# A change to a kernel

A Trainium2 kernel in Tile for eight cores. Each change is traced through the code before it is run; then its result is given, and at the end why.

## The reference

~~~python
import jax, jax.numpy as jnp
from jax import lax
import numpy as np
D_MODEL = 1024
BATCH = 1
SEQ = 1024
DEPTH = 1
N_META = 16
HEAD_DIM = 64
MIX_WIDTH = D_MODEL
W_A = MIX_WIDTH // 2
W_B = MIX_WIDTH - W_A
N_HEADS_A = W_A // HEAD_DIM
N_HEADS_B = W_B // HEAD_DIM
CONV_A_WIDTH = 3
CONV_B_WIDTH = 31
IN_PROJ_WIDTH = 3 * W_A + 2 * W_B
D_FF = ((8 * D_MODEL // 3 + 255) // 256) * 256
RMS_EPS = 1e-6
LN_EPS = 1e-5
kernel_name = "hybrid_shortconv_conformer_block"
def rms_norm(x, g):
    xf = x.astype(jnp.float32)
    y = xf * lax.rsqrt(jnp.mean(xf * xf, axis=-1, keepdims=True) + RMS_EPS)
    return (y * g.astype(jnp.float32)).astype(x.dtype)
def layer_norm(x, g, b):
    xf = x.astype(jnp.float32)
    mu = jnp.mean(xf, axis=-1, keepdims=True)
    var = jnp.mean(jnp.square(xf - mu), axis=-1, keepdims=True)
    y = (xf - mu) * lax.rsqrt(var + LN_EPS)
    return (y * g.astype(jnp.float32) + b.astype(jnp.float32)).astype(x.dtype)
def causal_depthwise_conv(u, w):
    k = w.shape[0]
    return lax.conv_general_dilated(
        u, w[:, None, :].astype(u.dtype),
        window_strides=(1,), padding=[(k - 1, 0)],
        dimension_numbers=("NWC", "WIO", "NWC"),
        feature_group_count=u.shape[-1])
def mixer(xn, w_in, conv_a_w, conv_b_w, conv_b_bias, ln_b_gain, ln_b_bias, w_out):
    h = jnp.einsum("btd,de->bte", xn, w_in)
    b_gate, c_gate, h_a, glu_val, glu_gate = jnp.split(
        h, [W_A, 2 * W_A, 3 * W_A, 3 * W_A + W_B], axis=-1)
    y_a = b_gate * causal_depthwise_conv(c_gate * h_a, conv_a_w)
    g = glu_val * jax.nn.sigmoid(glu_gate)
    z = causal_depthwise_conv(g, conv_b_w) + conv_b_bias.astype(g.dtype)
    y_b = jax.nn.silu(layer_norm(z, ln_b_gain, ln_b_bias))
    y = jnp.concatenate([y_a, y_b], axis=-1)
    return jnp.einsum("bte,ed->btd", y, w_out)
def swiglu(xn, w_gate, w_up, w_down):
    a = jnp.einsum("btd,df->btf", xn, w_gate)
    u = jnp.einsum("btd,df->btf", xn, w_up)
    return jnp.einsum("btf,fd->btd", jax.nn.silu(a) * u, w_down)
def setup_float32(seed: int = 0) -> dict:
    key = jax.random.key(0)
    ks = jax.random.split(key, 20)
    f32 = jnp.float32
    def nrm(k, shape, scale):
        return jax.random.normal(k, shape, f32) * scale
    def gain(k, n):
        return jnp.ones((DEPTH, n), f32) + 0.05 * jax.random.normal(k, (DEPTH, n), f32)
    return {
        "x": jax.random.normal(ks[0], (BATCH, SEQ, D_MODEL), f32),
        "meta_tokens": nrm(ks[1], (N_META, D_MODEL), 1.0),
        "pre_mix_norm": gain(ks[2], D_MODEL),
        "w_in": nrm(ks[3], (DEPTH, D_MODEL, IN_PROJ_WIDTH), D_MODEL ** -0.5),
        "conv_a_w": nrm(ks[4], (DEPTH, CONV_A_WIDTH, W_A), CONV_A_WIDTH ** -0.5),
        "conv_b_w": nrm(ks[5], (DEPTH, CONV_B_WIDTH, W_B), CONV_B_WIDTH ** -0.5),
        "conv_b_bias": nrm(ks[6], (DEPTH, W_B), 0.02),
        "ln_b_gain": gain(ks[7], W_B),
        "ln_b_bias": nrm(ks[8], (DEPTH, W_B), 0.02),
        "w_out": nrm(ks[9], (DEPTH, MIX_WIDTH, D_MODEL), MIX_WIDTH ** -0.5),
        "post_mix_norm": gain(ks[10], D_MODEL),
        "pre_ffn_norm": gain(ks[11], D_MODEL),
        "w_gate": nrm(ks[12], (DEPTH, D_MODEL, D_FF), D_MODEL ** -0.5),
        "w_up": nrm(ks[13], (DEPTH, D_MODEL, D_FF), D_MODEL ** -0.5),
        "w_down": nrm(ks[14], (DEPTH, D_FF, D_MODEL), D_FF ** -0.5),
        "post_ffn_norm": gain(ks[15], D_MODEL),
    }
def reference_float32(x, meta_tokens, pre_mix_norm, w_in, conv_a_w, conv_b_w, conv_b_bias,
              ln_b_gain, ln_b_bias, w_out, post_mix_norm, pre_ffn_norm,
              w_gate, w_up, w_down, post_ffn_norm):
    b = x.shape[0]
    meta = jnp.broadcast_to(meta_tokens[None].astype(x.dtype), (b, N_META, x.shape[-1]))
    h = jnp.concatenate([meta, x], axis=1)
    for l in range(DEPTH):
        mix = mixer(rms_norm(h, pre_mix_norm[l]), w_in[l], conv_a_w[l], conv_b_w[l],
                    conv_b_bias[l], ln_b_gain[l], ln_b_bias[l], w_out[l])
        h = h + rms_norm(mix, post_mix_norm[l])
        ff = swiglu(rms_norm(h, pre_ffn_norm[l]), w_gate[l], w_up[l], w_down[l])
        h = h + rms_norm(ff, post_ffn_norm[l])
    return h[:, N_META:, :]
_drawn_inputs = setup_float32
def setup_float32(seed=0):
    import zlib
    import numpy as np
    out = dict(_drawn_inputs(seed))
    spreads = {}
    factors = {'conv_b_bias': 3.372, 'ln_b_bias': 6.503}
    for name, (base, spread) in spreads.items():
        noise = np.random.default_rng([zlib.crc32(name.encode()), seed]).standard_normal(out[name].shape)
        drawn = base * np.exp(spread * noise) if base else spread * noise
        out[name] = __import__('jax').numpy.asarray(drawn.astype(out[name].dtype))
    for name, factor in factors.items():
        out[name] = (out[name] * factor).astype(out[name].dtype)
    return out
def setup_inputs():
    return {k: jnp.asarray(v).astype(jnp.bfloat16) for k, v in setup_float32(0).items()}
def reference(**inputs):
    out = reference_float32(**{k: v.astype(jnp.float32) for k, v in inputs.items()})
    return jax.tree.map(lambda v: v.astype(jnp.bfloat16), out)
~~~

## The kernel

This version passes the check below.

~~~python
import ml_dtypes
import numpy as np
import concourse.bass as bass
from concourse import mybir
from concourse.libnrt import logical_to_physical_core_id
from concourse.replica_groups import get_dma_mask_from_physical
BF = mybir.dt.bfloat16
F32 = mybir.dt.float32
I32 = mybir.dt.int32
ACT = mybir.ActivationFunctionType
ALU = mybir.AluOpType
RSQRT = ACT.Abs_reciprocal_sqrt
POOL = mybir.EngineType.Pool
SP = mybir.EngineType.SP
ACTE = mybir.EngineType.Activation
D = 1024
TOK = 128
META = 16
HALO = 32
NT = TOK + HALO
DFF = 1408
KT = D // 128
FT = DFF // 128
RMS_EPS = 1e-6
LN_EPS = 1e-5
ARMS = 256
def input_shard_spec():
    return {
        "w_gate": (None, None, "hbm"),
        "w_up": (None, None, "hbm"),
        "w_down": (None, "hbm", None),
    }
def core_of(arm, rank):
    logical = arm.logical - arm.logical % 8 + rank
    me = int(arm) % 128
    phys = logical_to_physical_core_id(logical, arm.node_id_4)
    return phys % 8, get_dma_mask_from_physical(me, phys)
def constants():
    p = np.arange(128)[:, None]
    ident = (p == np.arange(128)[None]).astype(np.float32)
    sel = np.zeros((128, 2, 34), np.float32)
    for pi in range(2):
        for m in range(32):
            k = 30 - (m - pi)
            if 0 <= k <= 30:
                sel[k, pi, m] = 0.5
        sel[31, pi, 32] = 1.0
        sel[32, pi, 33] = 1.0
    return np.concatenate([ident, sel.reshape(128, 68), np.zeros((128, 60))], axis=1).astype(ml_dtypes.bfloat16)
def kernel(tc, ins, outs):
    nc = tc.nc
    V, S, G, T = nc.vector, nc.scalar, nc.gpsimd, nc.tensor
    with (
        tc.manual_schedule(),
        tc.sbuf_pool(name="const", bufs=1) as cp,
        tc.sbuf_pool(name="wts", bufs=1) as wp,
        tc.sbuf_pool(name="act", bufs=1) as ap,
        tc.sbuf_pool(name="work", bufs=3) as kp,
        tc.sbuf_pool(name="tiny", bufs=4) as tp,
        tc.psum_pool(name="psum", bufs=8) as pp,
    ):
        def psum(shape, dt=F32):
            return pp.tile(shape, dt, tag="ps", name="ps")
        const_t = nc.inline_tensor(constants(), name="const_bf")
        cst = cp.tile([128, 256], BF, name="cst")
        ident = cst[:, 0:128]
        sel = cst[0:33, 128:196].rearrange("k (a m) -> k a m", a=2)
        made = cp.tile([128, 192], BF, name="made")
        ident2, blk = made[:, 0:64], made[:, 64:192]
        cmb = cp.tile([128, 256], F32, name="cmb")
        w_in = wp.tile([128, 5, KT, 512], BF, name="w_in", tag="early")
        w_in_src = ins["w_in"][0].rearrange("(k p) (s e) -> p s k e", p=128, s=5)
        w_out = wp.tile([128, KT, D], BF, name="w_out")
        w_out_src = ins["w_out"][0].rearrange("(k p) d -> p k d", p=128)
        w_g = wp.tile([128, KT, DFF], BF, name="w_g")
        w_u = wp.tile([128, KT, DFF], BF, name="w_u")
        gsrc = ins["w_gate"][0].rearrange("(k p) f -> p k f", p=128)
        usrc = ins["w_up"][0].rearrange("(k p) f -> p k f", p=128)
        xt = ap.tile([128, D], BF, name="xt")
        xhm = ap.tile([HALO, D], BF, name="xhm")
        V.memset(xhm[:], 0.0)
        x2 = ins["x"][0]
        ones = cp.tile([128, 128], BF, name="ones")
        V.memset(ones[:], 1.0)
        V.memset(blk, 0.0)
        for h in range(2):
            V.memset(blk[h * 64:(h + 1) * 64, h * 64:(h + 1) * 64], 1.0 / 512)
        for arm in tc.SwitchCoreId([SP], n=ARMS):
            r = arm.logical % 8
            nc.sync.dma_start(out=xt[:], in_=x2[r * TOK:(r + 1) * TOK, :])
        nc.sync.dma_start(out=w_in[:, 4, 0:2], in_=w_in_src[:, 4, 0:2])
        for arm in tc.SwitchCoreId([SP], n=ARMS):
            r = arm.logical % 8
            h = (r * TOK + (D - HALO)) % D
            if r:
                nc.sync.dma_start(out=xhm[:], in_=x2[h:h + HALO, :])
            else:
                nc.sync.dma_start(out=xhm[HALO - META:, :], in_=ins["meta_tokens"][:, :])
        eps = cp.tile([128, 2], F32, name="eps")
        V.memset(eps[:, 0:1], RMS_EPS)
        V.memset(eps[:, 1:2], LN_EPS)
        junk_a = cp.tile([128, 8], F32, name="junk_a")
        tables = []
        def act_table(fn):
            tables.append(fn)
            S.activation(junk_a[:, len(tables) - 1:len(tables)], eps[:, 0:1], fn)
        act_table(RSQRT)
        S.dma_start(out=cst[:], in_=const_t[:, :])
        prm = cp.tile([4, 512], BF, name="prm")
        S.dma_start(out=prm[3:4, :], in_=ins["ln_b_bias"][0:1, :])
        hg = [ap.tile([128, 512], BF, name=f"hg{o}") for o in range(2)]
        wbn = cp.tile([33, 512], BF, name="wbn")
        gns = cp.tile([8, 128], BF, name="gns")
        G.dma_start(out=gns[:], in_=ins["pre_mix_norm"][0].rearrange("(k p) -> k p", p=128))
        G.dma_start(out=wbn[0:31, :], in_=ins["conv_b_w"][0])
        G.dma_start(out=wbn[31:32, :], in_=ins["conv_b_bias"][0:1, :])
        G.dma_start(out=wbn[32:33, :], in_=ins["ln_b_gain"][0:1, :])
        G.dma_start(out=prm[0:3, :], in_=ins["conv_a_w"][0])
        gpm, gpr = [cp.tile([128, 512], BF, name=nm) for nm in ("gpm", "gpr")]
        for t, nm in ((gpm, "post_mix_norm"), (gpr, "pre_ffn_norm")):
            V.memset(t[:], 0.0)
            for h in range(2):
                G.dma_start(out=t[h * 64:(h + 1) * 64:32, :],
                            in_=ins[nm][0:1, h * 512:(h + 1) * 512].broadcast_to([2, 512]))
        for lo, hi in ((2, 4), (4, 8)):
            nc.sync.dma_start(out=w_in[:, 4, lo:hi], in_=w_in_src[:, 4, lo:hi])
        for s in (3, 1, 2, 0):
            for c in (slice(0, 256), slice(256, 512)):
                nc.sync.dma_start(out=w_in[:, s, :, c], in_=w_in_src[:, s, :, c])
        def halves(name, src, parts=2):
            t = cp.tile([128, D // parts], BF, name=name)
            for h in range(parts):
                n = 128 // parts
                nc.sync.dma_start(
                    out=t[h * n:(h + 1) * n, :],
                    in_=src[0:1, h * (D // parts):(h + 1) * (D // parts)].broadcast_to([n, D // parts]))
            return t
        for lo, hi in ((0, 4), (4, 6), (6, 8)):
            nc.sync.dma_start(out=w_out[:, lo:hi], in_=w_out_src[:, lo:hi])
        def ffn_loads(*cols):
            for lo, hi in cols:
                for w, src in ((w_g, gsrc), (w_u, usrc)):
                    for k in range(0, KT, 2):
                        nc.sync.dma_start(out=w[:, k:k + 2, lo:hi], in_=src[:, k:k + 2, lo:hi])
        ffn_loads((0, 256), (256, 512))
        ss0 = cp.tile([128, 4], F32, name="ss0")
        V.memset(ss0[:], 1.0)
        def keep_warm(n):
            warm = psum([128, 128])
            for _ in range(n):
                T.matmul(warm[:], ones[:], ones[:], start=True, stop=True)
        keep_warm(32)
        xn = ap.tile([128, D], BF, name="xn")
        junk1 = kp.tile([128, D], BF, tag="junk", name="junk", bufs=1)
        S.activation(junk1[:, 0:640], xt[:, 0:640], ACT.Square, accum_out=ss0[:, 0:1])
        V.scalar_tensor_tensor(out=xn[:, 0:384], in0=xt[:, 640:1024], scalar=1.0, in1=xt[:, 640:1024],
                               op0=ALU.mult, op1=ALU.mult, accum_out=ss0[:, 1:2])
        V.tensor_scalar(out=ss0[:, 2:3], in0=ss0[:, 1:2], scalar1=1.0 / D, scalar2=RMS_EPS,
                        op0=ALU.mult, op1=ALU.add)
        rs0 = cp.tile([128, 2], F32, name="rs0")
        gcol_ps = psum([128, 8])
        T.matmul(gcol_ps[:], gns[:], ident[0:8, 0:8], start=True, stop=True)
        keep_warm(1)
        gcol = cp.tile([128, 8], F32, name="gcol")
        S.activation(rs0[:, 0:1], ss0[:, 0:1], RSQRT, scale=1.0 / D, bias=ss0[:, 2:3])
        xhn = ap.tile([HALO, D], BF, name="xhn")
        for h in range(2):
            cs_ = slice(h * 512, (h + 1) * 512)
            V.tensor_scalar(out=xn[:, cs_], in0=xt[:, cs_], scalar1=rs0[:, 0:1], scalar2=None, op0=ALU.mult)
        V.tensor_copy(out=gcol[:], in_=gcol_ps[:])
        V.tensor_add(ident2, ident[:, 0:64], ident[:, 64:128])
        junk1 = kp.tile([128, D], BF, tag="junk", name="junk", bufs=1)
        S.activation(junk1[0:HALO, :], xhm[:], ACT.Square, accum_out=ss0[0:HALO, 3:4])
        S.activation(rs0[0:HALO, 1:2], ss0[0:HALO, 3:4], RSQRT, scale=1.0 / D, bias=eps[0:HALO, 0:1])
        xT = ap.tile([128, KT, NT], BF, name="xT")
        tps, tph = [psum([128, 2, 128]) for _ in range(4)], psum([128, KT, HALO])
        for k in range(KT):
            T.matmul(tps[k // 2][:, k % 2, :], xn[:, k * 128:(k + 1) * 128], ident, start=True, stop=True)
        for k in (0, 4):
            V.tensor_tensor(out=xT[:, k:k + 2, HALO:], in0=tps[k // 2][:],
                            in1=gcol[:, k:k + 2].unsqueeze(2).broadcast_to([128, 2, 128]), op=ALU.mult)
        for k in (2, 3, 6, 7):
            S.activation(xT[:, k, HALO:], tps[k // 2][:, k % 2, :], ACT.Copy, scale=gcol[:, k:k + 1])
        V.tensor_scalar(out=xhn[:], in0=xhm[:], scalar1=rs0[0:HALO, 1:2], scalar2=None,
                        op0=ALU.mult)
        tap = psum([128, 8, 34])
        def halo_T():
            for k in range(KT):
                T.matmul(tph[:, k, :], xhn[:, k * 128:(k + 1) * 128], ident[0:HALO, 0:HALO], start=True, stop=True)
            V.tensor_tensor(out=xT[:, :, 0:HALO], in0=tph[:], in1=gcol[:].unsqueeze(2).broadcast_to([128, KT, HALO]),
                            op=ALU.mult)
        toe = wp.tile([128, 8, 16, 2, 64], BF, name="toe", tag="toe")
        def build_toe(g, eng):
            eng.tensor_tensor(
                out=toe[:, g].rearrange("p j o (c d) -> p (j o) c d", d=2),
                in0=wt2[:, g].unsqueeze(2).broadcast_to([128, 32, 32, 2]),
                in1=ident2.rearrange("p (c d) -> p c d", d=2).unsqueeze(1).broadcast_to([128, 32, 32, 2]),
                op=ALU.mult,
            )
        def in_proj(sec, g, off):
            ps = psum([128, NT])
            for k in range(KT):
                T.matmul(ps[:, off:], w_in[:, sec, k, g * 128:(g + 1) * 128], xT[:, k, off:],
                         start=(k == 0), stop=(k == KT - 1))
            return ps
        gg = ap.tile([128, 8, NT // 2], BF, name="gg")
        gates = [psum([128, NT]) for _ in range(4)]
        pps = psum([128, 4, 4])
        pcol = cp.tile([128, 4, 4], F32, name="pcol")
        def gate(k, c, stop=False):
            for g in range(4):
                T.matmul(gates[g][:, c], w_in[:, 4, k, g * 128:(g + 1) * 128], xT[:, k, c],
                         start=(k == 0 and not stop), stop=stop)
        wt2 = cp.tile([128, 8, 32, 2], BF, name="wt2")
        zbias = cp.tile([128, 8], F32, name="zbias")
        lng = cp.tile([128, 8, 2], BF, name="lng")
        gd = cp.tile([128, 2, 8, 64], BF, name="gd")
        def taps():
            for pi in range(2):
                for g in range(8):
                    T.matmul(tap[pi * 64:(pi + 1) * 64, g, :], wbn[:, g * 64:(g + 1) * 64], sel[:, pi, :],
                             start=True, stop=True)
            S.copy(out=wt2[:], in_=tap[:, :, 0:32].unsqueeze(3).broadcast_to([128, 8, 32, 2]))
            S.copy(out=zbias[:].unsqueeze(2), in_=tap[:, :, 32:33])
            S.copy(out=lng[:], in_=tap[:, :, 33:34].broadcast_to([128, 8, 2]))
            for g in range(4):
                T.matmul(pps[:, g, :], prm[:, g * 128:(g + 1) * 128], ident[0:4, 0:4], start=True, stop=True)
            S.copy(out=pcol[:], in_=pps[:])
            act_table(ACT.Tanh)
        for k in range(4):
            gate(k, slice(HALO, NT))
        halo_T()
        taps()
        gate(4, slice(HALO, NT))
        gate(4, slice(0, HALO))
        for k in range(5, KT):
            gate(k, slice(0, NT))
        for k in range(3, -1, -1):
            gate(k, slice(0, HALO), k == 0)
        build_toe(6, G)
        build_toe(7, G)
        for h in range(2):
            G.tensor_copy(out=cmb[:, h * 64:(h + 1) * 64], in_=ident2)
        for a in range(4):
            r = slice(a * 32, (a + 1) * 32)
            G.tensor_copy(out=cmb[r, 128:256].rearrange("p (b c) -> p b c", b=4),
                          in_=ident[r, r].unsqueeze(1).broadcast_to([32, 4, 32]))
        xr = [ap.tile([128, 512], BF, name=f"xr{o}") for o in range(2)]
        xg = [ap.tile([128, 512], F32, name=f"xg{o}") for o in range(2)]
        gmr = ap.tile([128, 512], F32, name="gmr")
        for o in range(2):
            for h in range(2):
                G.tensor_copy(out=xr[o][h * 64:(h + 1) * 64, :],
                              in_=xt[o * 64:(o + 1) * 64, h * 512:(h + 1) * 512])
        th = []
        for g in range(4):
            t = ap.tile([128, NT], BF, name=f"th{g}")
            S.activation(t[:], gates[g][:], ACT.Tanh, scale=0.5)
            th.append(t)
        act_table(RSQRT)
        def glu_b(g):
            ps = in_proj(3, g, 0)
            for hh in range(2):
                rows = slice(hh * 64, (hh + 1) * 64)
                for p in range(2):
                    V.scalar_tensor_tensor(
                        out=gg[p * 64:(p + 1) * 64, 2 * g + hh, :],
                        in0=th[g][rows, p::2], scalar=1.0, in1=ps[rows, p::2],
                        op0=ALU.add, op1=ALU.mult)
        build_toe(0, V)
        build_toe(1, V)
        build_toe(2, V)
        for g in range(4):
            glu_b(g)
        build_toe(3, V)
        build_toe(4, V)
        cs = []
        A0 = HALO - 2
        for g in range(4):
            pc = in_proj(1, g, A0)
            t = ap.tile([128, NT], BF, name=f"cs{g}")
            S.copy(out=t[:, A0:], in_=pc[:, A0:])
            cs.append(t)
        z = ap.tile([128, 8, 64], BF, name="z")
        zq = ap.tile([128, 8, 64], BF, name="zq")
        NB = HALO // 2
        def conv(q):
            for g in ((0, 1, 2, 3) if q == 0 else (6, 7, 4, 5)):
                pz = psum([128, 64])
                for j in range(16):
                    T.matmul(pz[:], toe[:, g, j].rearrange("p o c -> p (o c)"),
                             gg[:, g, NB - j:NB - j + 64], start=(j == 0), stop=(j == 15))
                S.activation(z[:, g, :], pz[:], ACT.Identity, bias=zbias[:, g:g + 1])
        conv(0)
        build_toe(5, V)
        S.activation(zq[:, 0:4], z[:, 0:4], ACT.Square)
        ya = [ap.tile([128, TOK], F32, name=f"ca{g}") for g in range(4)]
        us = []
        for g in range(4):
            ph = in_proj(2, g, A0)
            u = kp.tile([128, NT], BF, tag="u", name="u", bufs=4)
            V.tensor_mul(u[:, A0:], cs[g][:, A0:], ph[:, A0:])
            us.append(u)
            if g in (1, 2):
                t = (gpm, gpr)[g - 1]
                V.stream_shuffle(t[:].bitcast(F32), t[:].bitcast(F32), [0] * 32)
            S.activation(ya[g][:], u[:, A0:NT - 2], ACT.Copy, scale=pcol[:, g, 0:1])
        G.tensor_mul(gmr[:], gpm[:], gpr[:])
        G.tensor_mul(xg[0][:], xr[0][:], gpr[:])
        conv(1)
        for gp in (0, 2):
            for j in (1, 2):
                for g in (gp, gp + 1):
                    V.scalar_tensor_tensor(out=ya[g][:], in0=us[g][:, A0 + j:NT - 2 + j], scalar=pcol[:, g, j:j + 1],
                                           in1=ya[g][:], op0=ALU.mult, op1=ALU.add)
        for p in range(2):
            V.tensor_tensor(
                out=gd[:, p].rearrange("q g (c d) -> q g c d", d=2),
                in0=ident[:, p * 64:(p + 1) * 64].rearrange("q (c d) -> q c d", d=2).unsqueeze(1)
                .broadcast_to([128, 8, 32, 2]),
                in1=lng[:].unsqueeze(2).broadcast_to([128, 8, 32, 2]), op=ALU.mult)
        S.activation(zq[:, 4:8], z[:, 4:8], ACT.Square)
        pst = psum([128, 2, 64])
        def stats(lo, hi):
            for g in range(lo, hi):
                T.matmul(pst[:, 0, :], blk, z[:, g, :], start=(g == 0), stop=(g == 7))
        def stats2(lo, hi):
            for g in range(lo, hi):
                T.matmul(pst2[:], blk, zq[:, g, :], start=(g == 0), stop=(g == 7))
        pst2 = psum([128, 64])
        yT = ap.tile([128, 8, TOK], BF, name="yT")
        pbs = []
        def b_proj(g):
            pb = psum([128, TOK])
            for k in range(KT):
                T.matmul(pb[:], w_in[:, 0, k, g * 128:(g + 1) * 128], xT[:, k, HALO:],
                         start=(k == 0), stop=(k == KT - 1))
            bs = kp.tile([128, TOK], BF, tag="bs", name="bs", bufs=4)
            return pb, bs
        def b_evac(g, pb, bs, eng):
            if eng is S:
                S.copy(out=bs[:], in_=pb[:])
            else:
                V.tensor_copy(out=bs[:], in_=pb[:])
            G.tensor_mul(yT[:, g, :], ya[g][:], bs[:])
        mu = pst[:, 0, :]
        m2 = ap.tile([128, 64], F32, name="m2")
        zc = ap.tile([128, 8, 64], F32, name="zc")
        var = ap.tile([128, 64], F32, name="var")
        rs = ap.tile([128, 64], F32, name="rs")
        zn = zq
        stats(0, 4)
        stats2(0, 4)
        b_evac(0, *b_proj(0), S)
        stats(4, 8)
        stats2(4, 8)
        S.activation(m2[:], mu, ACT.Square)
        V.tensor_sub(var[:], pst2[:], m2[:])
        V.tensor_scalar(out=var[:], in0=var[:], scalar1=0.0, scalar2=None, op0=ALU.max)
        V.tensor_sub(zc[:], z[:], mu.unsqueeze(1).broadcast_to([128, 8, 64]))
        pb1 = b_proj(1)
        S.activation(rs[:], var[:], RSQRT, bias=eps[:, 1:2])
        act_table(ACT.Silu)
        b_evac(1, *pb1, V)
        pb2, pb3 = b_proj(2), b_proj(3)
        for gp in range(2):
            g4 = slice(gp * 4, (gp + 1) * 4)
            V.tensor_mul(zn[:, g4, :], zc[:, g4, :], rs[:].unsqueeze(1).broadcast_to([128, 4, 64]))
            if gp == 0:
                b_evac(2, *pb2, V)
        b_evac(3, *pb3, V)
        def shuffle(gp):
            zs = psum([128, 2, 2, 64])
            for j in range(2):
                for p in range(2):
                    for hh in range(2):
                        g = (gp * 2 + j) * 2 + hh
                        T.matmul(zs[hh * 64:(hh + 1) * 64, j, p, :], gd[:, p, g, :], zn[:, g, :],
                                 start=True, stop=True)
            for j in range(2):
                g = gp * 2 + j
                S.activation(yT[:, 4 + g, :].rearrange("c (t p) -> c t p", p=2),
                             zs[:, j].rearrange("c p t -> c t p"), ACT.Silu, bias=pcol[:, g, 3:4])
        late = wp.tile([128, 5 * KT * 512], BF, name="late", tag="early")
        w_d = late[:, 0:FT * D].rearrange("p (i d) -> p i d", i=FT)
        aT = late[:, FT * D:FT * (D + 256)].rearrange("p (i t) -> p i t", i=FT)
        rest = late[:, FT * (D + 256):FT * (D + 256) + 6144]
        hres = [rest[:, o * 1024:(o + 1) * 1024].bitcast(F32) for o in range(2)]
        mixr = [rest[:, 2048 + o * 1024:3072 + o * 1024].bitcast(F32) for o in range(2)]
        mixg = [rest[:, 4096 + o * 512:4608 + o * 512] for o in range(2)]
        mixs = [rest[:, 5120 + o * 512:5632 + o * 512] for o in range(2)]
        dsrc = ins["w_down"][0].rearrange("(k p) d -> p k d", p=128)
        HTo = ap.tile([128, 2, 4, 2, 64], BF, name="HTo")
        HTp = ap.tile([128, 2, 4, 2, 64], BF, name="HTp")
        rp0 = ap.tile([128, 512], BF, name="rp0")
        rpq = [ap.tile([128, 256], BF, name=f"rpq{o}") for o in range(2)]
        got = wp.tile([128, 4, 8, 256], BF, name="got", tag="toe")
        got0 = got[:, 0:2].rearrange("p a r c -> p (a r c)").rearrange("p (r c) -> p r c", r=8)
        gotq = [got[:, 2], got[:, 3]]
        r2c = ap.tile([128, 2], F32, name="r2c")
        r2p = ap.tile([128, 2], F32, name="r2p")
        shared = [HTp, r2p, rp0, *rpq, got]
        with tc.collective(replica_groups=[list(range(8))], shared_outs=[t[:] for t in shared], sems=10) as cc:
            own, reads = cc.sems[9], []
            def to_pair(dst, src, sem):
                reads.append(src)
                for arm in tc.SwitchCoreId([POOL], n=ARMS):
                    pnc, mask = core_of(arm, (arm.logical % 8) ^ 1)
                    cc.remote_dma(dst, src, remote_sem=sem, pid=pnc, routing_id=arm.pa.rid, dma_engine_mask=mask,
                                  local_sem=own)
                cc.wait_inc(sem, 16, acquire=[dst])
            def out_proj(ps, o, ks):
                for k in ks:
                    for h in range(2):
                        T.matmul(ps[h * 64:(h + 1) * 64, :], yT[:, k, o * 64:(o + 1) * 64],
                                 w_out[:, k, h * 512:(h + 1) * 512], start=(k == 0), stop=(k == KT - 1))
            def tiny(nm):
                return tp.tile([128, 1], F32, tag=nm, name=nm, bufs=4)
            def sumsq(src, n=512, ss=None):
                junk = kp.tile([128, D], BF, tag="junk", name="junk", bufs=1)
                ss = tiny("ss")[:] if ss is None else ss
                S.activation(junk[:, :n], src, ACT.Square, accum_out=ss)
                return ss
            def combine(ss, four=False):
                pt = psum([128, ss.shape[-1]])
                T.matmul(pt[:], cmb[:, 128:256] if four else cmb[:, 0:128], ss, start=True, stop=True)
                return pt
            def inv_root(pt, r=None):
                r = tp.tile([128, pt.shape[-1]], F32, tag="r", name="r", bufs=4) if r is None else r
                S.activation(r[:], pt[:], RSQRT, scale=1.0 / D, bias=eps[:, 0:1])
                return r
            mix = [psum([128, 512]) for o in range(2)]
            V.memset(mixr[0][0:1, 0:1], 0.0)
            halfc = [slice(0, 256), slice(256, 512)]
            r1 = [tiny("r1") for _ in range(2)]
            def post_norm(o, ss):
                V.tensor_mul(mixr[o][:, halfc[0]], mix[o][:, halfc[0]], gmr[:, halfc[0]])
                pt = combine(ss)
                inv_root(pt, r1[o])
                V.tensor_mul(mixr[o][:, halfc[1]], mix[o][:, halfc[1]], gmr[:, halfc[1]])
                if o == 0:
                    G.tensor_mul(xg[1][:], xr[1][:], gpr[:])
                for c in halfc:
                    V.scalar_tensor_tensor(out=hg[o][:, c], in0=mixr[o][:, c], scalar=r1[o][:], in1=xg[o][:, c],
                                           op0=ALU.mult, op1=ALU.add)
            def transposed(o, hc):
                ps = psum([128, 2, 2, 64])
                for kk in range(2):
                    c = (hc * 2 + kk) * 128
                    T.matmul(ps[:, kk].rearrange("p h t -> p (h t)"), hg[o][:, c:c + 128], ident,
                             start=True, stop=True)
                if o == hc:
                    V.tensor_copy(out=HTo[:, o, hc * 2:hc * 2 + 2], in_=ps[:])
                else:
                    S.copy(out=HTo[:, o, hc * 2:hc * 2 + 2], in_=ps[:])
            def send_half(o):
                to_pair(HTp[:, o], HTo[:, o], cc.sems[o])
            out_proj(mix[0], 0, [0])
            shuffle(0)
            out_proj(mix[0], 0, [1])
            shuffle(1)
            act_table(RSQRT)
            out_proj(mix[0], 0, (2, 4, 5, 3))
            out_proj(mix[1], 1, [0])
            out_proj(mix[0], 0, (6, 7))
            ss = sumsq(mix[0][:])
            out_proj(mix[1], 1, range(1, 5))
            post_norm(0, ss)
            out_proj(mix[1], 1, range(5, 8))
            ss = sumsq(mix[1][:])
            transposed(0, 0)
            transposed(0, 1)
            send_half(0)
            def gate_up(tiles, H, o=None, js=(0, 1), ks=((0, 1, 4, 5, 2, 3, 6, 7),)):
                base = 128 * (H is HTp)
                for j in js:
                    w = (w_g, w_u)[j]
                    for kk in ks:
                        for i in tiles:
                            ps = early[i] if i < EARLY else late_ps[i]
                            for k in kk:
                                if o is None:
                                    rhs, dst = H[:, :, k % 4, k // 4, :], ps[:, j, base:base + 128]
                                else:
                                    rhs, dst = H[:, o, k % 4, k // 4, :], ps[:, j, base + o * 64:base + (o + 1) * 64]
                                T.matmul(dst, w[:, k, i * 128:(i + 1) * 128], rhs, start=(k == 0), stop=(k == 7))
            kparts = ((0, 1, 4, 5), (2, 3, 6, 7))
            late_ps = {}
            r2b = ap.tile([128, 256], F32, name="r2b")
            aus = {}
            def glu_a(i, ps):
                t = kp.tile([128, 2, 256], F32, tag="au", name="au", bufs=3)
                V.tensor_mul(t[:], ps[:], r2b[:].unsqueeze(1).broadcast_to([128, 2, 256]))
                sg = kp.tile([128, 256], BF, tag="sg", name="sg")
                S.activation(sg[:], t[:, 0, :], ACT.Silu)
                aus[i] = (sg, t)
            def glu_b2(i):
                sg, t = aus.pop(i)
                V.tensor_mul(aT[:, i, :], sg[:], t[:, 1, :])
            def glu(i, ps):
                glu_a(i, ps)
                if i:
                    glu_b2(i - 1)
            def row_of(col):
                w = kp.tile([128, 128], F32, tag="bc", name="bc", bufs=2)
                V.tensor_scalar(out=w[:], in0=ones[:], scalar1=col, scalar2=0.5, op0=ALU.mult, op1=ALU.mult)
                return w
            def spread(w, dst):
                T.matmul(dst, w[:], cmb[:, 0:64], start=True, stop=True)
            EARLY = 4
            early = [psum([128, 2, 256]) for _ in range(EARLY)]
            post_norm(1, ss)
            gate_up((0, 1), HTo, 0, ks=kparts)
            for o in range(2):
                S.copy(out=mixs[o], in_=mix[o][:])
            gate_up([2], HTo, 0, [0])
            transposed(1, 0)
            transposed(1, 1)
            send_half(1)
            gate_up([3], HTo, 0, [0])
            G.memset(w_g[0:1, 0, 512:513], 0.0)
            ffn_loads((512, 768), (768, 1024), (1024, 1408))
            ssb = cp.tile([128, 2], F32, name="ssb")
            for o in range(2):
                V.tensor_mul(mixg[o], mixs[o], gpm[:])
                V.scalar_tensor_tensor(out=hres[o], in0=mixg[o], scalar=r1[o][:], in1=xr[o][:],
                                       op0=ALU.mult, op1=ALU.add)
                sumsq(hres[o], ss=ssb[:, o:o + 1])
            gate_up((0, 1), HTo, 1, ks=kparts)
            for o in (0, 1):
                gate_up((2, 3), HTo, o, [1])
            gate_up((2, 3), HTo, 1, [0])
            gate_up([0], HTp, 0)
            gate_up([1], HTp, 0)
            inv_root(combine(ssb[:]), r2c)
            act_table(ACT.Silu)
            to_pair(r2p[:], r2c[:], cc.sems[8])
            G.memset(w_d[0:1, 0, 0:1], 0.0)
            for lo, hi in ((0, 2), (2, 4), (4, 6), (6, 8), (8, 10), (10, 11)):
                nc.sync.dma_start(out=w_d[:, lo:hi], in_=dsrc[:, lo:hi])
            gpf = halves("gpf", ins["post_ffn_norm"])
            gpq = halves("gpq", ins["post_ffn_norm"], 4)
            gate_up([0], HTp, 1)
            gate_up([1], HTp, 1)
            gate_up([2], HTp)
            rows_ps = psum([128, 256])
            spread(row_of(r2c[:, 0:1]), rows_ps[:, 0:64])
            spread(row_of(r2c[:, 1:2]), rows_ps[:, 64:128])
            gate_up([3], HTp)
            spread(row_of(r2p[:, 0:1]), rows_ps[:, 128:192])
            spread(row_of(r2p[:, 1:2]), rows_ps[:, 192:256])
            S.copy(out=r2b[:], in_=rows_ps[:])
            for i in range(EARLY):
                glu(i, early[i])
            for i in range(EARLY, FT):
                late_ps[i] = psum([128, 2, 256])
                gate_up([i], HTo)
                gate_up([i], HTp)
                glu(i, late_ps.pop(i))
            glu_b2(FT - 1)
            act_table(RSQRT)
            hq = [ap.tile([128, 256], F32, name=f"hq{o}") for o in range(2)]
            for o in range(2):
                for q in range(4):
                    src = (q // 2) * 64 + o * 32
                    G.tensor_copy(out=hq[o][q * 32:(q + 1) * 32, :],
                                  in_=hres[1][src:src + 32, (q % 2) * 256:(q % 2 + 1) * 256])
            def down(t0, parts, extra=None, midway=None, when=6):
                n, w = 128 // parts, D // parts
                ps = psum([128, w])
                for i in range(FT):
                    for q in range(parts):
                        T.matmul(ps[q * n:(q + 1) * n, :], aT[:, i, t0:t0 + n], w_d[:, i, q * w:(q + 1) * w],
                                 start=(i == 0), stop=(i == FT - 1 and extra is None), tile_position=(0, q * n))
                    if i == when and midway is not None:
                        midway()
                if extra is not None:
                    for q in range(parts):
                        T.matmul(ps[q * n:(q + 1) * n, :], ident[:, q * n:(q + 1) * n], extra[:],
                                 start=False, stop=True, tile_position=(0, q * n))
                return ps
            def partial(ps, t0, dst, sem):
                part = ap.tile([128, ps.shape[-1]], BF, name=f"part{t0}")
                V.tensor_copy(out=part[:], in_=ps[:])
                to_pair(dst[:], part[:], sem)
                return part
            pid2 = nc.partition_id(engines=[SP, ACTE, POOL])
            def norm_a(ps, g):
                w = g.shape[-1]
                ss = sumsq(ps[:], w)
                fg = kp.tile([128, 512], F32, tag="fg", name="fg", bufs=2)
                V.tensor_mul(fg[:, :w], ps[:], g[:])
                return ss, fg
            def norm_b(pt, fg, res, got, sem):
                w = res.shape[-1]
                r = inv_root(pt)
                fin = ap.tile([128, w], BF, name=f"fin{sem}")
                V.scalar_tensor_tensor(out=fin[:], in0=fg[:, :w], scalar=r[:], in1=res[:],
                                       op0=ALU.mult, op1=ALU.add)
                for arm in tc.SwitchCoreId([POOL], n=ARMS):
                    rank = arm.logical % 8
                    pnc, mask = core_of(arm, 0)
                    if rank == 0:
                        G.tensor_copy(out=got[:, 0, :], in_=fin[:])
                        cc.wait_inc(cc.sems[sem], sum(bin(core_of(arm, r)[1]).count("1") for r in range(1, 8)),
                                    acquire=[got[:]])
                    else:
                        cc.remote_dma(got[:, rank, :], fin[:], remote_sem=cc.sems[sem], pid=pnc,
                                      routing_id=arm.pa.rid, dma_engine_mask=mask, local_sem=own)
                return fin
            pts = {}
            partial(down(128, 2), 0, rp0, cc.sems[2])
            p0 = down(0, 2, rp0)
            ss, fg0 = norm_a(p0, gpf)
            def mid0():
                pts[0] = combine(ss)
            p = down(192, 4, None, mid0)
            fin0 = norm_b(pts[0], fg0, hres[0], got0, 5)
            part1 = partial(p, 64, rpq[0], cc.sems[3])
            part2 = partial(down(224, 4), 96, rpq[1], cc.sems[4])
            p1 = down(64, 4, rpq[0])
            ss, fg1 = norm_a(p1, gpq)
            def mid1():
                pts[1] = combine(ss, True)
            p2 = down(96, 4, rpq[1], mid1, 4)
            fin1 = norm_b(pts[1], fg1, hq[0], gotq[0], 6)
            ss, fg2 = norm_a(p2, gpq)
            fin2 = norm_b(combine(ss, True), fg2, hq[1], gotq[1], 7)
            for arm in tc.SwitchCoreId([POOL], n=ARMS):
                n = 0 if arm.logical % 8 == 0 else bin(core_of(arm, 0)[1]).count("1")
                cc.wait_inc(own, len(reads) * 16 + 3 * n, block_collective=True,
                            acquire_for_writing=[*reads, *([f[:] for f in (fin0, fin1, fin2)] if n else [])])
        rows = outs[0][0].rearrange("(r t) d -> t r d", t=TOK)
        with tc.If(pid2 == 0):
            for h, eng in enumerate((nc.sync, S)):
                eng.dma_start(out=rows[0:64, :, h * 512:(h + 1) * 512], in_=got0[h * 64:(h + 1) * 64])
            for o, engines in enumerate(((nc.sync, S), (nc.sync, S))):
                r0 = 64 + o * 32
                for q in range(4):
                    engines[q % 2].dma_start(out=rows[r0:r0 + 32, :, q * 256:(q + 1) * 256],
                                             in_=gotq[o][q * 32:(q + 1) * 32])
~~~

## The check

Each version is built for the chip and then run in the instruction-level simulator with its race detector on. The run must end, and the outputs must be finite and agree with the reference within bounds. A version can fail by a data race, a semaphore race, a deadlock, NaN or inf, wrong values, a read of memory that it has not written, or a refusal by the build. The simulator fills memory that was never written with NaN and refuses most reads of bytes that still belong to an earlier tile. Tile gives a tile its slot at its first write; tiles of one tag take their slots in the order in which the code first writes them, while other ready work may be reordered; a deadlock over slots is found when the kernel is built.

## Change 1, to the kernel above

~~~diff
--- before.py
+++ after.py
@@ -1,5 +1,3 @@
-import ml_dtypes
-import numpy as np
 import concourse.bass as bass
 from concourse import mybir
 from concourse.libnrt import logical_to_physical_core_id
@@ -35,18 +33,6 @@
     me = int(arm) % 128
     phys = logical_to_physical_core_id(logical, arm.node_id_4)
     return phys % 8, get_dma_mask_from_physical(me, phys)
-def constants():
-    p = np.arange(128)[:, None]
-    ident = (p == np.arange(128)[None]).astype(np.float32)
-    sel = np.zeros((128, 2, 34), np.float32)
-    for pi in range(2):
-        for m in range(32):
-            k = 30 - (m - pi)
-            if 0 <= k <= 30:
-                sel[k, pi, m] = 0.5
-        sel[31, pi, 32] = 1.0
-        sel[32, pi, 33] = 1.0
-    return np.concatenate([ident, sel.reshape(128, 68), np.zeros((128, 60))], axis=1).astype(ml_dtypes.bfloat16)
 def kernel(tc, ins, outs):
     nc = tc.nc
     V, S, G, T = nc.vector, nc.scalar, nc.gpsimd, nc.tensor
@@ -61,10 +47,9 @@
     ):
         def psum(shape, dt=F32):
             return pp.tile(shape, dt, tag="ps", name="ps")
-        const_t = nc.inline_tensor(constants(), name="const_bf")
-        cst = cp.tile([128, 256], BF, name="cst")
-        ident = cst[:, 0:128]
-        sel = cst[0:33, 128:196].rearrange("k (a m) -> k a m", a=2)
+        ident = cp.tile([128, 128], BF, name="ident")[:]
+        sel = cp.tile([33, 2, 34], BF, name="sel")
+        half = cp.tile([33, 64], BF, name="half")
         made = cp.tile([128, 192], BF, name="made")
         ident2, blk = made[:, 0:64], made[:, 64:192]
         cmb = cp.tile([128, 256], F32, name="cmb")
@@ -82,6 +67,8 @@
         x2 = ins["x"][0]
         ones = cp.tile([128, 128], BF, name="ones")
         V.memset(ones[:], 1.0)
+        V.memset(half[:], 0.5)
+        V.memset(sel[:], 0.0)
         V.memset(blk, 0.0)
         for h in range(2):
             V.memset(blk[h * 64:(h + 1) * 64, h * 64:(h + 1) * 64], 1.0 / 512)
@@ -105,8 +92,8 @@
             tables.append(fn)
             S.activation(junk_a[:, len(tables) - 1:len(tables)], eps[:, 0:1], fn)
         act_table(RSQRT)
-        S.dma_start(out=cst[:], in_=const_t[:, :])
         prm = cp.tile([4, 512], BF, name="prm")
+        S.dma_start(out=prm[0:3, :], in_=ins["conv_a_w"][0])
         S.dma_start(out=prm[3:4, :], in_=ins["ln_b_bias"][0:1, :])
         hg = [ap.tile([128, 512], BF, name=f"hg{o}") for o in range(2)]
         wbn = cp.tile([33, 512], BF, name="wbn")
@@ -115,7 +102,13 @@
         G.dma_start(out=wbn[0:31, :], in_=ins["conv_b_w"][0])
         G.dma_start(out=wbn[31:32, :], in_=ins["conv_b_bias"][0:1, :])
         G.dma_start(out=wbn[32:33, :], in_=ins["ln_b_gain"][0:1, :])
-        G.dma_start(out=prm[0:3, :], in_=ins["conv_a_w"][0])
+        def pick(out, src, pattern, base):
+            G.affine_select(out=out, in_=src, pattern=pattern, compare_op=ALU.is_equal, fill=0.0, base=base,
+                            channel_multiplier=1)
+        pick(ident, ones[:], [[-1, 128]], 0)
+        pick(sel[0:31, :, 0:32], half[0:31].rearrange("k (a m) -> k a m", a=2), [[-1, 2], [1, 32]], -30)
+        for m, row in ((32, 31), (33, 32)):
+            pick(sel[:, :, m:m + 1], ones[0:33, 0:2].unsqueeze(2), [[0, 2], [0, 1]], -row)
         gpm, gpr = [cp.tile([128, 512], BF, name=nm) for nm in ("gpm", "gpr")]
         for t, nm in ((gpm, "post_mix_norm"), (gpr, "pre_ffn_norm")):
             V.memset(t[:], 0.0)
@@ -149,7 +142,7 @@
             warm = psum([128, 128])
             for _ in range(n):
                 T.matmul(warm[:], ones[:], ones[:], start=True, stop=True)
-        keep_warm(32)
+        keep_warm(28)
         xn = ap.tile([128, D], BF, name="xn")
         junk1 = kp.tile([128, D], BF, tag="junk", name="junk", bufs=1)
         S.activation(junk1[:, 0:640], xt[:, 0:640], ACT.Square, accum_out=ss0[:, 0:1])
~~~

### Trace

**Step 1. The hunks in order.**
- Imports: `ml_dtypes` and `numpy` go.
- `constants()` goes; it held an identity and the `sel` table.
- `cst` [128,256] BF and the inline tensor go. New in pool `const`: `ident` [128,128] as an AP, `sel` [33,2,34], `half` [33,64], all BF.
- Two VectorE memsets are added: `half` to 0.5 and `sel` to 0.0.
- The ACT-queue load of `cst` goes. The load of `prm[0:3]` moves from the Pool queue to the ACT queue.
- Four `affine_select` calls on GpSimd, through `pick`, write `ident` and `sel`.
- `keep_warm(32)` becomes `keep_warm(28)`. No semaphore or PSUM tag changes.

**Step 2. Are any removed names still used?** `np.` and `ml_dtypes` occurred only in `constants()`. `const_t` occurred only in its definition and in the removed load. `cst` fed only `ident`, `sel` and that load. The later loop variable `cs` and slice `cs_` are other names. New names `half`, `pick`, `m` and `row` meet `halves`, `halfc`, `m2`, `row_of` and `rows`, all distinct. Nothing dangles.

**Step 3. Does `ident` hold the identity?** `pick(ident, ones[:], [[-1, 128]], 0)` evaluates `0 + 1*p - j`, keeps `in_` where that equals 0, and fills 0.0 elsewhere.
- p=0: j=0 keeps 1.0; j=1 gives -1, so 0.0.
- p=64: only j=64 is kept.
- p=127: only j=127 is kept.

Output and input are both [128,128] BF in SBUF. All 128 rows and columns are written, so no reader of `ident` meets unwritten bytes. `ones` is filled by `V.memset(ones[:], 1.0)` earlier in the code. The values 1.0 and 0.0 equal the old table exactly.

**Step 4. Does the tap part of `sel` match the old formula?** The old rule was `k = 30 - (m - pi)` with 0.5 stored at row k when 0 <= k <= 30. The new call has pattern `[[-1, 2], [1, 32]]`, base -30, so the test is `p - a + m - 30 == 0`, that is p = 30 + a - m.
- a=0, m=0: row 30. Old: 30.
- a=1, m=0: row 31, outside `sel[0:31]`, so none. Old: 31 > 30, none.
- a=1, m=16: row 15. Old: 30-15 = 15.
- a=0, m=31: row -1, none in either.
- a=1, m=31: row 0 in both.

The input `half[0:31]` viewed as [31,2,32] has exactly 64 columns, and the output view `sel[0:31, :, 0:32]` is [31,2,32]. The kept value is 0.5. The tables agree.

**Step 5. What do rows 31 and 32, and columns 32 and 33, hold?** `V.memset(sel[:], 0.0)` covers the whole tile, so rows 31 and 32 of columns 0 to 31 are zero as before. For (m=32, row=31), the test is `p - 31 == 0` over [33,2,1]: row 31 gets 1.0 in both `a`, all others 0.0. For (33, 32), row 32 gets 1.0. The old code set `sel[31, pi, 32] = 1.0` and `sel[32, pi, 33] = 1.0`. Input `ones[0:33, 0:2].unsqueeze(2)` is [33,2,1], equal in shape to the output. The column writes do not touch columns 0 to 31, so the 0.5 values survive.

**Step 6. Who orders the memset of `sel` against the Pool writes, and those against the readers?** The memset is on VectorE and comes first in the code; the picks on GpSimd overlap it, so this is a write after write across engines. Tile records overlapping accesses and inserts the semaphore. The matmuls in `taps()` read `sel[:, pi, :]` on TensorE after that, and `gcol_ps` reads `ident[0:8, 0:8]`; both come later in the code than the picks. `V.tensor_add(ident2, ident[:, 0:64], ident[:, 64:128])` is likewise later. Each read waits on the Pool write.

**Step 7. Pool reading what Pool wrote.** The Trainium skill's GPSIMD page warns that consecutive Pool instructions are not a barrier between the eight cores when one reads partitions another wrote. `G.tensor_copy(out=cmb[r, 128:256]..., in_=ident[r, r]...)` reads partitions r of `ident`, and core k wrote partitions 16k to 16k+15 of it. Input and output partitions are equal, so each core reads its own rows. The builds `build_toe(6, G)` and `(7, G)` read `ident2`, a VectorE product, under a cross-engine dependency.

**Step 8. Are the operands legal?** GpSimd touches only SBUF here: `ident`, `sel`, `ones`, `half`; no PSUM. Every operand starts at partition 0, and partitions come from dim 0. BF views start on multiples of 2 bytes: column 33 of `sel` starts at byte 66. As a matmul operand `sel[:, pi, :]` is [33,34], starting at partition 0 like `wbn[:, ...]`, contraction 33 on both sides. The Trainium skill does not say more on `affine_select`; its tests involve integers from -127 to 127, so precision of the index is no concern.

**Step 9. The moved `prm` load.** `prm[0:3, :]` and `prm[3:4, :]` are now both on the ACT queue, into disjoint partitions. Issue order does not order completion, but nothing needs the two ordered with each other. The first reader is `T.matmul(pps[:, g, :], prm[:, ...], ident[0:4, 0:4])`, which depends on both loads. All four rows have a writer.

**Step 10. Can the new Pool work form a cycle?** The picks need only `ones`, `half` and `sel` memsets, early on VectorE with nothing from Pool ahead of them. The `gpm`/`gpr` loads that follow on Pool need VectorE memsets that sit ahead of the first VectorE reader of `ident`, namely `V.tensor_add(ident2, ...)`. TensorE waits on `ident` at `gcol_ps`, and no pick waits on TensorE. The chain runs one way.

**Step 11. Is there room?** In bytes per partition: const 11456, weights 135168 (40960 + 16384 + 45056 + 32768), act about 47168, work 17152, tiny 384; about 211328 before the change against 212992 usable. The change removes 512 and adds 256 + 160 (136 padded) + 128 = 544, so 32 more: about 211360. It fits, with about 1,400 bytes left.

**Step 12. `keep_warm(28)`.** One [128,128] PSUM tile, each matmul with `start=True, stop=True`; its result is never read. Four fewer repeats change time only.

**Step 13. Weighing.** No fault was found. The riskiest new access is the TensorE read of `sel` after a VectorE memset and three Pool writes; it closes on `V.memset(sel[:], 0.0)` covering all bytes, the index arithmetic of Steps 4 and 5, and dependencies that Tile tracks. The residual doubt is a builder rule on `affine_select` with zero steps in its pattern. The forecast is that the version passes.

Verdict before the run: it passes the check (chance of passing: 92 in 100).

### Result

The version passed the check.

## Why change 1 passed

A near version gave wrong values:

~~~text
AssertionError: relative error 2.257249e-02 > 2e-2
assert 0.02257248591332452 < 0.02
~~~

From that version to this one:

~~~diff
--- before.py
+++ after.py
@@ -69,4 +69,5 @@
         V.memset(ones[:], 1.0)
         V.memset(half[:], 0.5)
+        V.memset(sel[:], 0.0)
         V.memset(blk, 0.0)
         for h in range(2):
@@ -93,4 +94,5 @@
         act_table(RSQRT)
         prm = cp.tile([4, 512], BF, name="prm")
+        S.dma_start(out=prm[0:3, :], in_=ins["conv_a_w"][0])
         S.dma_start(out=prm[3:4, :], in_=ins["ln_b_bias"][0:1, :])
         hg = [ap.tile([128, 512], BF, name=f"hg{o}") for o in range(2)]
@@ -101,10 +103,9 @@
         G.dma_start(out=wbn[31:32, :], in_=ins["conv_b_bias"][0:1, :])
         G.dma_start(out=wbn[32:33, :], in_=ins["ln_b_gain"][0:1, :])
-        G.dma_start(out=prm[0:3, :], in_=ins["conv_a_w"][0])
         def pick(out, src, pattern, base):
             G.affine_select(out=out, in_=src, pattern=pattern, compare_op=ALU.is_equal, fill=0.0, base=base,
                             channel_multiplier=1)
         pick(ident, ones[:], [[-1, 128]], 0)
-        pick(sel[:, :, 0:32], half[:].rearrange("k (a m) -> k a m", a=2), [[-1, 2], [1, 32]], -30)
+        pick(sel[0:31, :, 0:32], half[0:31].rearrange("k (a m) -> k a m", a=2), [[-1, 2], [1, 32]], -30)
         for m, row in ((32, 31), (33, 32)):
             pick(sel[:, :, m:m + 1], ones[0:33, 0:2].unsqueeze(2), [[0, 2], [0, 1]], -row)
~~~

The place where this most easily breaks is the tap part of `sel`. Row 31 of `wbn` is `conv_b_bias`, row 32 `ln_b_gain`; in columns 0 to 31 both rows must select nothing.

The near version picked over all 33 rows: `pick(sel[:, :, 0:32], half[:]...` with base -30. Its test is p - a + m - 30 == 0. At p=31, a=1, m=0 that is 31 - 1 + 0 - 30 = 0, so `sel[31, 1, 0]` received 0.5. The old table has k = 31 there, which `if 0 <= k <= 30` rejects. Row 32 never matches: its smallest value is 32 - 1 + 0 - 30 = 1.

`taps()` then put 0.5 × `conv_b_bias` into column 0 of `tap[64:128]`. As `wt2`, that is j=0, o=0: an odd token weighted into the even output just before it, which a causal conv must not have. The error is finite and small, which fits the message, 2.257249e-02 > 2e-2.

This version picks `sel[0:31, :, 0:32]` from `half[0:31]`, and `V.memset(sel[:], 0.0)` supplies the zeros in rows 31 and 32 that the shorter pick no longer writes. The deciding rule comes from the code: the affine test knows no row limit, so the slice must state it.

On a chip. No chip run of this version is shown, and a pass in the simulator leaves that open.

The trace in hindsight. The forecast was right. Steps 4 and 5 decided it: Step 4 tested a=1, m=0, found row 31 and noted it lies outside `sel[0:31]`; Step 5 found the zeros.

Step 7 is false: "each core reads its own rows". Pool cores count from the operand's start partition, so for r = 32 to 63 core 0 reads rows that core 2 wrote. What closes it: `build_toe(6, G)`, ahead on Pool, waits for `ident2`, and `V.tensor_add(ident2, ...)` waits for the pick of `ident`.

Step 2 is false in "loop variable `cs`": it is the list `cs = []`, harmless. Step 11 recounts to 211360 bytes, as written.

The pass settles for the checker Step 13's doubt about zero steps in the `affine_select` pattern.

To carry over. When a host-built selection table is replaced by an affine test on the device, solve the test at the rows just past the valid range, and check that rows left out of the slice get their zeros from another write.
